# A change to a kernel

A Trainium2 kernel in raw Bass. Each change is traced through the code before it is run; then its result is given, and at the end why.

## The inputs

From the reference program:

~~~python
D_MODEL = 1024
BATCH = 1
SEQ = 256
DEPTH = 2
MEM_LEN = 256
MLA_HEADS = 8
MLA_NOPE_DIM = 64
MLA_ROPE_DIM = 32
MLA_V_DIM = 64
Q_LORA_RANK = 384
KV_LORA_RANK = 256
ROPE_THETA = 10000.0
DIL_HEADS = 8
DIL_HEAD_DIM = 64
DIL_PATTERNS = ((128, 1), (512, 4), (2048, 16))
N_BUCKETS = 32
MAX_DISTANCE = 2048
X_HEADS = 4
X_HEAD_DIM = D_MODEL // X_HEADS
D_FF = 4 * D_MODEL
Q_BLOCK = 128
EPS = 1e-6
MLA_WIDTH = MLA_HEADS * MLA_V_DIM
DIL_WIDTH = DIL_HEADS * DIL_HEAD_DIM
MIX_WIDTH = MLA_WIDTH + DIL_WIDTH
MLA_QK_DIM = MLA_NOPE_DIM + MLA_ROPE_DIM
IN_WIDTH = Q_LORA_RANK + KV_LORA_RANK + MLA_ROPE_DIM + 3 * DIL_WIDTH
DEPTH_2 = 1
D_MIX = D_MODEL
HEAD_DIM = 64
SG_WIDTH = D_MIX // 2
SG_GROUPS = SG_WIDTH // HEAD_DIM
SG_CHUNK = 128
NSA_WIDTH = D_MIX - SG_WIDTH
NSA_HEADS = NSA_WIDTH // HEAD_DIM
NSA_KV_HEADS = 2
NSA_GROUP = NSA_HEADS // NSA_KV_HEADS
KV_WIDTH = NSA_KV_HEADS * HEAD_DIM
N_BRANCH = 3
CMP_BLOCK = 32
CMP_STRIDE = 16
CMP_HIDDEN = 256
SLC_BLOCK = 64
def setup_inputs(seed=0):
    out = dict(first_inputs(seed))
    for name, value in second_inputs(seed + 1).items():
        if name != "x":
            out[name + "_2"] = value
    return out
def setup_inputs(seed=0):
    import zlib
    import numpy as np
    out = dict(_drawn_inputs(seed))
    spreads = {}
    factors = {'norm_mix_g_2': 2.695,
     'sg_ln_g_2': 8.0,
     'sg_ln_b_2': 8.0,
     'sg_b_2': 2.82,
     'q_norm_g_2': 8.0,
     'k_norm_g_2': 8.0,
     'cmp_b1_2': 8.0,
     'cmp_b2_2': 8.0,
     'mix_out_g_2': 3.217,
     'norm_mem_g_2': 8.0,
     'mem_kv_norm_g_2': 8.0,
     'mem_q_norm_g_2': 8.0,
     'mem_k_norm_g_2': 8.0,
     'norm_ffn_g_2': 7.173}
    for name, (base, spread) in spreads.items():
        noise = np.random.default_rng([zlib.crc32(name.encode()), seed]).standard_normal(out[name].shape)
        drawn = base * np.exp(spread * noise) if base else spread * noise
        out[name] = __import__('jax').numpy.asarray(drawn.astype(out[name].dtype))
    for name, factor in factors.items():
        out[name] = (out[name] * factor).astype(out[name].dtype)
    return out
~~~

## The kernel

This version passes the check below. Parts that the changes do not touch are left out, as marked.

~~~python
from contextlib import ExitStack
import numpy as np
import concourse.bass as bass
from concourse import mybir
F32 = mybir.dt.float32
F32R = mybir.dt.float32r
I32 = mybir.dt.int32
ALU = mybir.AluOpType
ACT = mybir.ActivationFunctionType
AX = mybir.AxisListType
P = 128
T = 256
TI = T // P
D = 1024
KD = D // P
# ... lines 16 to 24 left out
HEADS = 8
# ... lines 26 to 29 left out
G_PRE_MIX, G_POST_MIX, G_MEM, G_PRE_X, G_POST_X, G_PRE_MLP, G_POST_MLP, G_Q, G_KV = (
# ... lines 31 to 76 left out
N_MIX, N_MEM, N_KV, N_FFN, N_B1, N_MQ, N_MK, N_SGB, N_Q, N_K, N_B2, N_POS, N_ROWS = (
    0, 8, 16, 24, 32, 36, 37, 38, 46, 47, 50, 52, 84)
N_CMP = 15
GELU_A, GELU_B = 0.044715, (2 / np.pi) ** 0.5
PER = {
    "slab_used": 64, "stat_mm": 7, "kpe_mm": 1, "scores": 16, "p_turned": 16, "pv": 16, "o_turned": 8,
    "first_bank": 5,
    "sumsq": 12,
    "slab_hi": 64, "act_hi": 32, "eps_sq": 3, "square": 24, "root": 7, "c_square": 1, "c_hi": 5, "kpe": 1,
    "v_evac": 6, "probs": 16, "pt_a": 8, "xkv_evac": 8, "o_hi": 8, "a_evac": 12, "h_sq": 16,
    "slab_lo": 64, "act_lo": 32, "rstd": 4, "back_inv": 3, "x_back": 8, "both_roots": 1, "gains": 1, "g_next": 1, "rope_k": 1, "z_evac": 20, "c_norm": 2,
    "c_lo": 5, "biased": 12, "neg_max": 16, "pt_v": 8, "o_evac": 8, "rinv": 8, "o_lo": 8,
    "x_part": 24, "x_new": 24, "up_scaled": 16, "h_lo": 16,
}
# ... lines 91 to 102 stand in the diff
     ("pv", 12), ("pv", 13), ("turn", 14), ("turn", 15), ("ot", 4), ("ot", 5), ("pv", 14), ("pv", 15),
# ... lines 104 to 110 stand in the diff
          ("mem", 2): ("mem2", 2), ("ot", 2): ("ot2", 10), ("slab", 19): ("w0", 2), ("hs", 6): ("hs6", 6),
          ("scores", 12): ("scores12", 14), ("ot", 4): ("ot4", 2), ("slab", 25): ("mo0", 2)}
TE_ORDER_2 = (
    [("pair", 0), ("stat", 0), ("slab", 2), ("slab", 3), ("slab", 4), ("hs", 0), ("sgw", 0), ("sgw", 1),
     ("slab", 5), ("slab", 6), ("hs", 1), ("hs", 2), ("slab", 7), ("cht", 0), ("slab", 8), ("slab", 9), ("cht", 1),
     ("slab", 10), ("hs", 3)]
    + [("scores", u) for u in range(4)] + [("slab", 11), ("slab", 12), ("turn", 0), ("scores", 4), ("turn", 1),
     ("pv", 0), ("scores", 5), ("turn", 2), ("pv", 1), ("slab", 13), ("turn", 3), ("pv", 2), ("turn", 4), ("pv", 3),
     ("slab", 14), ("turn", 5), ("pv", 4), ("pv", 5)]
    + [("vturn", 0), ("cscores", 0), ("cscores", 1)] + [("mem", b) for b in range(4)]
    + [("scores", u) for u in range(6, 10)] + [("slab", 15), ("sgu", 0), ("sgu", 1), ("slab", 16), ("hs", 4), ("hs", 5),
     ("cturn", 0), ("cpv", 0), ("cpv", 1), ("turn", 6), ("scores", 10), ("turn", 7), ("pv", 6), ("scores", 11),
     ("turn", 8), ("pv", 7), ("slab", 17), ("turn", 9), ("pv", 8), ("turn", 10), ("pv", 9), ("turn", 11), ("pv", 10),
     ("pv", 11), ("slab", 18)] + [("ot", b) for b in range(4)]
    + [("slab", s) for s in range(19, 23)] + [("pair", 23), ("stat", 1), ("hs", 6), ("hs", 7)]
    + [("scores", u) for u in range(12, 16)] + [("turn", 12), ("turn", 13), ("pv", 12), ("turn", 14), ("pv", 13),
     ("turn", 15), ("pv", 14), ("pv", 15)] + [("ot", 4), ("ot", 5)]
    + [("slab", 25), ("slab", 26), ("pair", 27), ("stat", 2)] + [("slab", s) for s in range(29, 51)]
    + [("out", 0)] + [("slab", s) for s in range(51, 55)] + [("out", 1)] + [("slab", s) for s in range(55, 59)]
# ... lines 130 to 157 left out
def bank_uses_2():
    uses = []
    for kind, n in TE_ORDER_2:
        if kind == "slab":
            uses += slab_banks_2(n)
        elif kind == "pair":
            uses += slab_banks_2(n) + slab_banks_2(n + 1)
        elif kind == "scores":
            uses.append((f"scores{n}", "biased" if n < 12 else "probs", n + 1))
        elif kind == "turn":
            uses.append((f"turn{n}", *pt_signal(n)))
        elif kind == "pv":
# ... lines 170 to 176 left out
        else:
            signal = {"stat": "root", "sgw": "sgw_evac", "hs": "hs_root", "vturn": "vblk", "cht": "ch_evac",
                      "cscores": "c_biased", "sgu": "sgu_evac", "cturn": "cturn_evac", "ot": "o_lo", "out": "out_evac"}[kind]
# ... lines 180 to 195 left out
def slab_banks(s):
# ... lines 197 to 200 left out
    if s < 9:
        return [(f"z{s}", "v_evac", 2 * (s - 6))]
    if s < 11:
        return [(f"uq{b}", "z_evac", 9 + b) for b in (2 * (s - 9), 2 * (s - 9) + 1)]
    if s == 11:
        return [("uk0", "z_evac", 14), ("uk1", "z_evac", 16), ("uv0", "v_evac", 5), ("uv1", "v_evac", 6)]
# ... lines 207 to 214 left out
def bank_uses():
    uses = []
    for kind, n in TE_ORDER:
        if kind in ("slab", "half"):
# ... lines 219 to 221 left out
        elif kind == "pair":
# ... lines 223 to 225 left out
        elif kind == "kpe":
            uses.append(("kpe", "kpe", 1))
        elif kind == "scores":
            uses.append((f"scores{n}", "biased", n + 1) if n < 12 else (f"scores{n}", "probs", n + 1))
        elif kind == "turn":
            uses.append((f"turn{n}", *pt_signal(n)))
        elif kind == "ot":
            uses.append((f"ot{n}", "o_lo", n + 1))
# ... lines 234 to 252 left out
def build(nc, A, out):
    ctx = ExitStack()
    with ctx:
        def sem(name):
            return ctx.enter_context(nc.semaphore(name))
        def sb(name, shape, dt=F32, on=ctx):
            return on.enter_context(nc.sbuf_tensor(name, shape, dt))
# ... lines 260 to 268 left out
        toep = sb("toep", [P, HEADS, T])
# ... lines 270 to 280 left out
        rstd = sb("rstd", [P, T + TI])
# ... lines 282 to 289 left out
        with early:
# ... lines 291 to 293 left out
            v_dil = sb("v_dil", [P, TI, 512], on=early)
            o_tok = sb("o_tok", [P, TI, 512], on=early)
            o_hi = sb("o_hi", [P, KD, T], F32R, on=early)
# ... lines 297 to 305 left out
        sig = {name: sem(name) for name in PER}
        raw_loaded = [sem(f"raw_loaded{r}") for r in range(RAW)]
        i_load = {n: sem("i_" + n) for n in ("cst", "x", "mem", "gains", "pos", "relb", "rows", "skew", "toep", "gains_2",
# ... lines 309 to 322 left out
        def value(name, layer, n):
            return layer * PER[name] + (n + (PER[name] if name in CREDIT else 0))
# ... lines 325 to 416 left out
        def split_hi(act, layer, s):
            loads = s // RAW + 1 + (second(layer) and s >= 3)
            act.wait_ge(raw_loaded[s % RAW], layer * (16 * 32) + 16 * loads)
            if 64 * layer + s >= RING:
                act.wait_ge(sig["slab_used"], value("slab_used", layer, s - RING + 1))
            pieces = split_views_2 if second(layer) else split_views
            views = pieces(s if s < 64 else 0, w_hi[:, slot(layer, s)], raw[:, s % RAW])
            for n, (d, r) in enumerate(views):
                ins = act.activation(d, r, ACT.Copy)
            ins.then_inc(sig["slab_hi"], 1)
        def split_lo(dve, layer, s):
            dve.wait_ge(sig["slab_hi"], value("slab_hi", layer, s + 1))
            sp = s if s < 64 else 0
            pieces = split_views_2 if second(layer) else split_views
            for (d, r), (h, _) in zip(pieces(sp, w_lo[:, slot(layer, s)], raw[:, s % RAW]),
                                      pieces(sp, w_hi[:, slot(layer, s)], raw[:, s % RAW])):
                ins = dve.tensor_tensor(d, r, h.bitcast(F32), ALU.subtract)
            ins.then_inc(sig["slab_lo"], 1)
# ... lines 435 to 441 left out
        def bank(use, layer=0):
            return banks[(INDEX_2 if second(layer) else INDEX)[use] % N_BANKS]
# ... lines 444 to 464 left out
        def columns_slab(pe, layer, s, o, src_hi, src_lo, ready=None, first=True, last=True):
# ... lines 466 to 474 left out
            ins.then_inc(sig["slab_used"], 1)
        def slab_pair(pe, layer, s, names, ready):
# ... lines 477 to 506 left out
            ins.then_inc(sig["slab_used"], 2)
        def half_slab(pe, layer, s, o, src_hi, src_lo, half):
# ... lines 509 to 517 left out
            if half:
                ins.then_inc(sig["slab_used"], 1)
        def rows_slab(pe, layer, s, o, src_hi, src_lo):
# ... lines 521 to 527 left out
            ins.then_inc(sig["slab_used"], 1)
# ... lines 529 to 544 left out
        latents = vx[:, :, :].rearrange("p i n -> p (i n)").rearrange("p (k t) -> p k t", t=T)
# ... lines 546 to 579 left out
        def _(sp):
            for name in CREDIT:
                sp.sem_inc(sig[name], PER[name])
            sp.dma_start(ident, A["shape_constants"][:, C_IDENT:C_IDENT + P]).then_inc(i_load["ident"], 16)
            sp.dma_start(q_t[:, :, :].rearrange("p a b -> p (a b)").rearrange("p (i n) -> p i n", i=TI),
                         A["x"][0].rearrange("(i p) n -> p i n", p=P)).then_inc(i_load["x"], 16)
            sp.dma_start(k_t[:, :, :].rearrange("p a b -> p (a b)").rearrange("p (i n) -> p i n", i=TI),
                         A["mem"][0].rearrange("(i p) n -> p i n", p=P)).then_inc(i_load["mem"], 16)
# ... lines 588 to 614 left out
        def _(pool):
# ... lines 616 to 631 left out
            pool.dma_start(vx[:, 0, 0:T].bitcast(I32), bass.AP(A["positions"].tensor, 0, [[0, P], [1, T]]))\
                .then_inc(i_load["pos"], 16)
            pool.dma_start(v_mla[0:8, 1, P:3 * P].rearrange("r (l c) -> r l c", l=DEPTH),
                           A["pre_mix_g"].rearrange("l (r c) -> r l c", c=P)).then_inc(i_load["first_gain"], 16)
            pool.dma_start(small[0:32, 0:8], A["rel_bias"]).then_inc(i_load["relb"], 16)
            for name, row in (("pre_mix_g", G_PRE_MIX), ("post_mix_g", G_POST_MIX), ("mem_g", G_MEM),
# ... lines 638 to 641 left out
                pool.dma_start(v_mla[row:row + n, 0, 0:2 * P].rearrange("r (l c) -> r l c", l=DEPTH),
                               A[name].rearrange("l (r c) -> r l c", c=P)).then_inc(i_load["gains"], 16)
            add_squares(0, 0)
            pool.wait_ge(i_evac, 7)
            pool.dma_start(toep_rows, qk_dil[0:HEADS, 0:2, :].rearrange("h a b -> h (a b)"))\
                .then_inc(i_load["rows"], 16)
            pool.wait_ge(i_load["rows"], 16)
            pool.dma_start(toep_skew, bass.AP(toep_rows.tensor, 0, [[512, HEADS], [0, P], [1, 512]]))\
                .then_inc(i_load["skew"], 16)
            pool.wait_ge(i_load["skew"], 16)
            pool.dma_start(toep[:, :, :], bass.AP(toep_skew.tensor, P - 1, [[511, P], [P * 512, HEADS], [1, T]]))\
                .then_inc(i_load["toep"], 16)
# ... lines 654 to 664 left out
            pool.wait_ge(sig["slab_used"], value("slab_used", DEPTH - 1, 64))
# ... lines 666 to 685 left out
        def _(act):
            act.dma_start(cst[:, P:C_END], A["shape_constants"][:, P:C_END]).then_inc(i_load["cst"], 16)
            act.wait_ge(i_clear, 4)
            for row, src in gain_rows_2(A):
# ... lines 690 to 694 left out
                act.dma_start(dst, src).then_inc(i_load["gains_2"], 16)
            act.wait_ge(i_load["mem"], 16)
# ... lines 697 to 699 left out
            act.wait_ge(i_load["cst"], 16)
            act.wait_ge(i_stat, TI)
            act.activation(root[:, 0:TI], row_sum[:, 0:TI], ACT.Sqrt, scale=1.0 / D, bias=eps)\
                .then_inc(i_stat, 1)
            def scaled_hi(layer, first, src, dst, gain, n=8, src_ready=None, square=None, gains=g_cur, k0=0, k1=None):
                for k in range(k0, n if k1 is None else k1):
                    if src_ready is not None:
                        src_ready(k)
                    name = "act_hi" if n == 8 else "c_hi"
                    act.activation(dst[:, k], src[:, k], ACT.Copy, scale=gains[:, gain + k:gain + k + 1])\
                        .then_inc(sig[name], 1)
                    if square is not None and k % 2:
                        if gains is g_cur or gains is g_next:
                            act.activation(qk_dil[:, k - 1:k + 1, :], src[:, k - 1:k + 1], ACT.Square)\
                                .then_inc(sig["square"], 1)
                        else:
                            squares(layer, square, k // 2, src[:, k - 1:k + 1])
                    if square in (2, 4, 6) and (gains is g_cur or gains is g_next) and k == 2:
                        act.activation(eps_tile, branch_root, ACT.Square, scale=(8 * EPS) ** 0.5)\
                            .then_inc(sig["eps_sq"], 1)
# ... lines 720 to 724 left out
            def root_of(layer, stat, use, width, d=D):
                act.wait_ge(sig["stat_mm"], value("stat_mm", layer, stat + 1))
                act.activation(root[:, 0:width], bank(use, layer)[:, 0:width], ACT.Sqrt, scale=1.0 / d, bias=eps)\
                    .then_inc(sig["root"], 1)
            def branch_root_of(layer, stat):
                act.wait_ge(sig["stat_mm"], value("stat_mm", layer, stat + 1))
                act.activation(branch_root, bank(f"stat{stat}", layer)[:, 0:T], ACT.Sqrt, scale=1.0 / D, bias=eps)\
                    .then_inc(sig["root"], 1)
            def x_root_of(layer, stat, use, width):
                act.wait_ge(sig["stat_mm"], value("stat_mm", layer, stat + 1))
                act.activation(root[:, 0:width], bank(use, layer)[:, 0:width], ACT.Sqrt, scale=1.0 / D)\
                    .then_inc(sig["root"], 1)
            def load_table(func):
                act.activation(small[:, 12:13], eps, func)
            def branch_out(layer, norm, first_slab, first, per_bank=1):
                name = {2: "mix", 4: "xo", 6: "down"}[norm]
                pos = {2: 1, 4: 3, 6: 5}[norm]
                for b in range(4):
# ... lines 743 to 746 left out
                    act.wait_ge(sig["slab_used"], value("slab_used", layer, s + per_bank))
                    squares(layer, pos, b, halves(bank(f"{name}{b}")[:, :]))
                    act.activation(qk_dil[:, 2 * b:2 * b + 2, :], halves(bank(f"{name}{b}")[:, :]), ACT.Copy)\
                        .then_inc(sig["a_evac"], 1)
            def exps(layer, u, heads, keys, col, src=None, step=1):
# ... lines 752 to 755 left out
                for h in range(heads):
                    r = w[:, h, :] if src is None else src[:, h, :]
                    c = slice(col + step * h, col + step * h + 1)
                    ins = act.activation(w[:, h, :], r, ACT.Exp, bias=neg_max[:, c], accum_out=row_sum[:, c])
                ins.then_inc(sig["probs"], 1)
            def causal_exps(layer, u):
                i, heads, kt = (unit_2 if second(layer) else unit)(u % 6)
                exps(layer, u, len(heads), P * kt, 16 * (u // 6) + 8 * i + heads[0], step=heads.step)
# ... lines 764 to 770 left out
            def turned_out(layer, u):
                act.wait_ge(sig["p_turned"], value("p_turned", layer, u + 1))
                if u >= PT_RING:
                    act.wait_ge(sig["pv"], value("pv", layer, u - PT_RING + 1))
                act.activation(p_t[:, u % PT_RING, :], bank(f"turn{u}", layer)[:, :], ACT.Copy)\
                    .then_inc(sig["pt_a"], 1)
            def o_part(layer, b, tile0, i):
                act.wait_ge(sig["o_turned"], value("o_turned", layer, b + 1))
                act.activation(o_hi[:, tile0:tile0 + 4, P * i:P * i + P],
                               bank(f"ot{b}", layer)[:, :].rearrange("p (a t) -> p a t", a=4), ACT.Copy)\
                    .then_inc(sig["o_hi"], 1)
            act.wait_ge(i_evac, 5)
            scaled_hi(0, 0, x_t, act_hi, 0, square=0, gains=g_pre[:, 0, :])
            split_hi(act, 0, 0)
            split_hi(act, 0, 1)
            for b in range(4):
                act.wait_ge(i_turned, 6 + b)
                act.activation(mem_t[:, 2 * b:2 * b + 2, :], halves(banks[4 + b][:, :]), ACT.Copy)\
# ... lines 789 to 794 left out
            for layer in range(DEPTH):
                act.wait_ge(sig["gains"], value("gains", layer, 1))
                split_hi(act, layer, 3)
                (x_root_of if layer else root_of)(layer, 0, "stat0", T + TI)
                split_hi(act, layer, 4)
                split_hi(act, layer, 5)
                split_hi(act, layer, 6)
                act.wait_ge(sig["z_evac"], value("z_evac", layer, 4))
                act.activation(kx_t[:, 0:5, :], latents[:, 0:5, :], ACT.Square).then_inc(sig["c_square"], 1)
                act.wait_ge(sig["stat_mm"], value("stat_mm", layer, 2))
                if layer:
                    act.wait_ge(sig["back_inv"], value("back_inv", layer - 1, 3))
                act.activation(root[:, 0:T], bank("stat1")[:, 0:T], ACT.Sqrt, scale=1.0 / Q_RANK, bias=eps)
                act.activation(root[:, T:2 * T], bank("stat1")[:, T:2 * T], ACT.Sqrt, scale=1.0 / KV_RANK,
# ... lines 809 to 861 stand in the diff
                        o_part(layer, 3, 0, 1)
# ... lines 863 to 871 stand in the diff
                          src_ready=lambda k: act.wait_ge(sig["x_new"], value("x_new", layer, k + 1)))
                split_hi(act, layer, 26)
                split_hi(act, layer, 27)
                x_root_of(layer, 3, "stat3", T)
                load_table(ACT.Exp)
                split_hi(act, layer, 28)
                split_hi(act, layer, 29)
                for u in range(12, 16):
                    exps(layer, u, 2, T, 32 + 2 * (u - 12), halves(bank(f"scores{u}")[:, :]))
                    if u == 13:
                        split_hi(act, layer, 30)
                        turned_out(layer, 13)
                load_table(ACT.Sqrt)
                o_part(layer, 4, 0, 0)
                turned_out(layer, 15)
                o_part(layer, 5, 0, 1)
                o_part(layer, 6, 4, 0)
                o_part(layer, 7, 4, 1)
                branch_out(layer, 4, 28, 4)
                branch_root_of(layer, 4)
                scaled_hi(layer, 24, x_t, act_hi, G_PRE_MLP, square=4,
# ... lines 893 to 901 left out
                scaled_hi(layer, 32, x_t, act_hi, 0, square=6, gains=g_next,
# ... lines 903 to 909 left out
            def head_root(n, width, scale, bias):
                act.wait_ge(once["hs_mm"], n + 1)
                act.activation(head_sq[:, n % 2, 0:width], bank(f"hs{n}", DEPTH)[:, 0:width], ACT.Sqrt,
                               scale=scale, bias=bias).then_inc(once["hs_root"], 1)
            def hidden_tanh(kind):
                c = slice(60 * kind, 60 * kind + 60)
                act.wait_ge(once["ch_poly"], kind + 1)
                act.activation(ch_y[:, c], ch_z[:, c], ACT.Tanh, scale=GELU_B).then_inc(once["ch_tanh"], 1)
                act.wait_ge(once["ch_g"], kind + 1)
                act.activation(ch_hi[:, c], ch_z[:, c], ACT.Copy, scale=0.5).then_inc(once["ch_hi"], 1)
            def gelu_in(b):
                dst = (v_dil if b < 2 else vx)[:, :, 256 * (b % 2):256 * (b % 2) + 256]
                act.wait_ge(sig["slab_used"], v2("slab_used", 12 + b))
                for i in range(TI):
                    ins = act.activation(dst[:, i], bank(f"g{b}", DEPTH)[:, T * i:T * i + T], ACT.Copy,
                                         scale=rstd[:, T + i:T + i + 1])
# ... lines 926 to 930 left out
            def gelu_tanh(b):
                act.wait_ge(once["g_poly"], b + 1)
                act.activation(gelu_part[b % 2], gelu_part[b % 2], ACT.Tanh, scale=GELU_B)\
# ... lines 934 to 940 left out
            def ab_root(n):
                act.wait_ge(once["ab_var"], 2 * n + 2)
                c = slice(2 * n, 2 * n + 2)
                act.activation(ab_stat[:, c], ab_stat[:, c], ACT.Sqrt, scale=1.0 / 512, bias=eps)\
# ... lines 945 to 955 left out
            act.activation(mem_stat[:, 0:2], mem_stat[:, 0:2], ACT.Sqrt, scale=1.0 / D, bias=eps)\
                .then_inc(once["mem_root"], 1)
            act.wait_ge(once["cin"], 1)
            act.activation(cin_hi, cin, ACT.Copy).then_inc(once["cin_hi"], 1)
# ... lines 960 to 965 left out
            for n in range(2):
                act.wait_ge(once["sgw_turned"], n + 1)
                act.activation(sg_w[:, 4 * n:4 * n + 4], bank(f"sgw{n}", DEPTH)[:, :].rearrange(
                    "p (g t) -> p g t", g=4), ACT.Copy).then_inc(once["sgw_evac"], 1)
# ... lines 970 to 980 left out
            causal_exps(DEPTH, 0)
            causal_exps(DEPTH, 1)
            act.wait_ge(sig["slab_used"], v2("slab_used", 10))
            act.wait_ge(once["neg_rstd"], 1)
            for i in range(TI):
                ins = act.activation(gates[:, i], bank("gates", DEPTH)[:, 24 * i:24 * i + 24].rearrange(
                    "p (h b) -> p h b", b=3), ACT.Exp, scale=neg_rstd[:, i:i + 1])
            ins.then_inc(once["gate_exp"], 1)
            split_hi(act, DEPTH, 13)
            causal_exps(DEPTH, 2)
            causal_exps(DEPTH, 3)
            split_hi(act, DEPTH, 14)
            gelu_in(0)
            causal_exps(DEPTH, 4)
            turned_out(DEPTH, 1)
            split_hi(act, DEPTH, 15)
            gelu_in(1)
            causal_exps(DEPTH, 5)
            gelu_tanh(0)
            turned_out(DEPTH, 3)
            gelu_tanh(1)
            split_hi(act, DEPTH, 16)
            turned_out(DEPTH, 5)
# ... lines 1004 to 1015 left out
            for v in range(2):
                act.wait_ge(once["c_ready"], v + 1)
                act.activation(c_p[:, v], c_p[:, v], ACT.Exp).then_inc(once["c_exp"], 1)
            act.wait_ge(sig["slab_used"], v2("slab_used", 15))
            for k in range(8):
                act.wait_ge(once["mem_turned"], k // 2 + 1)
                act.activation(act_hi[:, k], bank(f"mem{k // 2}", DEPTH)[:, T * (k % 2):T * (k % 2) + T], ACT.Copy,
                               scale=g_2[:, N_KV + k:N_KV + k + 1]).then_inc(sig["act_hi"], 1)
# ... lines 1024 to 1038 left out
            for n in range(2):
                act.wait_ge(sig["slab_used"], v2("slab_used", 18 + n))
# ... lines 1041 to 1096 left out
        def _(dve):
# ... lines 1098 to 1102 left out
            dve.wait_ge(i_load["cst"], 16)
            dve.wait_ge(i_load["pos"], 16)
# ... lines 1105 to 1135 left out
            def inverse_root(layer, stat, dst, src):
                n = stat + 1 if second(layer) else {0: 1, 1: 2, 3: 3, 5: 4}[stat]
                dve.wait_ge(sig["root"], value("root", layer, stat + 1))
                dve.reciprocal(dst, src).then_inc(sig["rstd"], 1)
                dve.wait_ge(sig["rstd"], value("rstd", layer, n))
# ... lines 1141 to 1146 left out
            def scaled(layer, use, dst, scale, slab=None, cols=None):
                if slab is not None:
                    dve.wait_ge(sig["slab_used"], value("slab_used", layer, slab + 1))
# ... lines 1150 to 1152 left out
            def bias_and_max(layer, u):
                i, heads, kt = (unit_2 if second(layer) else unit)(u % 6)
                n, w, step = len(heads), P * kt, heads.step
                dve.wait_ge(sig["scores"], value("scores", layer, u + 1))
                if u >= P_RING:
                    dve.wait_ge(sig["p_turned"], value("p_turned", layer, u - P_RING + 1))
                dst = probs[:, u % P_RING, :].rearrange("p (h k) -> p h k", k=w)
                if u < 6 and not second(layer):
                    table = toep[:, heads[0]:heads[0] + step * (n - 1) + 1:step, T - w:T]
                else:
                    table = causal[:, T - w:T].unsqueeze(1).broadcast_to([P, n, w])
                dve.tensor_tensor(dst, bank(f"scores{u}", layer)[:, :].rearrange("p (h k) -> p h k", k=w), table,
                                  ALU.add).then_inc(sig["biased"], 1)
                dve.wait_ge(sig["biased"], value("biased", layer, u + 1))
                c = 16 * (u // 6) + 8 * i + heads[0]
                dve.tensor_reduce(neg_max[:, c:c + step * (n - 1) + 1:step], dst, AX.X, ALU.max, negate=True)\
                    .then_inc(sig["neg_max"], 1)
            def turned_out(layer, u):
                dve.wait_ge(sig["p_turned"], value("p_turned", layer, u + 1))
                if u >= PT_RING:
                    dve.wait_ge(sig["pv"], value("pv", layer, u - PT_RING + 1))
                dve.tensor_copy(p_t[:, u % PT_RING, :], bank(f"turn{u}", layer)[:, :]).then_inc(sig["pt_v"], 1)
            def o_out(layer, b, u, col, n):
                dve.wait_ge(sig["probs"], value("probs", layer, u + 1))
                dve.reciprocal(row_inv[:, col:col + n], row_sum[:, col:col + n]).then_inc(sig["rinv"], 1)
                dve.wait_ge(sig["rinv"], value("rinv", layer, b + 1))
                dve.wait_ge(sig["pv"], value("pv", layer, u + 1))
                if b >= TI:
                    dve.wait_ge(sig["o_turned"], value("o_turned", layer, b - TI + 1))
                w = 512 // n
                dve.tensor_tensor(o_tok[:, b % TI, :].rearrange("p (h d) -> p h d", h=n),
                                  bank(f"o{b}", layer)[:, :].rearrange("p (h d) -> p h d", h=n),
                                  row_inv[:, col:col + n].unsqueeze(2).broadcast_to([P, n, w]), ALU.mult)\
                    .then_inc(sig["o_evac"], 1)
            def o_rest(layer, b, tile0, i):
                dve.wait_ge(sig["o_hi"], value("o_hi", layer, b + 1))
                t = slice(P * i, P * i + P)
                dve.tensor_tensor(o_lo[:, tile0:tile0 + 4, t], bank(f"ot{b}", layer)[:, :].rearrange(
                    "p (a t) -> p a t", a=4), o_hi[:, tile0:tile0 + 4, t].bitcast(F32), ALU.subtract)\
# ... lines 1192 to 1217 left out
            def rescaled(layer, norm):
                dve.wait_ge(sig["square"], value("square", layer, 8 * norm + 12))
                for j in range(4):
                    pair = x_t[:, 2 * j:2 * j + 2, :]
                    dve.tensor_tensor(pair, pair, twice(back_scale), ALU.mult).then_inc(sig["x_back"], 1)
                dve.wait_ge(sig["x_back"], value("x_back", layer, 4 * norm + 4))
            def hidden_up(layer, used, split):
                for b in range(17):
                    if b < 16:
                        dve.wait_ge(sig["slab_used"], value("slab_used", layer, used + b))
                        if b >= P_RING:
                            dve.wait_ge(sig["h_sq"], value("h_sq", layer, b - P_RING + 1))
                        dve.scalar_tensor_tensor(halves(probs[:, b % P_RING, :]), halves(bank(f"up{b}", layer)[:, :]),
                                                 0.0, twice(rstd[:, 0:T]), ALU.max, ALU.mult)\
# ... lines 1232 to 1255 left out
            for layer in range(DEPTH):
# ... lines 1257 to 1259 left out
                inverse_root(layer, 0, rstd[:, :], root[:, 0:T + TI])
                dve.tensor_tensor(rope_k[:, :], rope[:, :], rstd[:, 0:T], ALU.mult).then_inc(sig["rope_k"], 1)
                scaled(layer, "z0", latents[:, 0:2, :], 1.0, 0)
                scaled(layer, "z1", latents[:, 2:4, :], 1.0, 1)
                split_lo(dve, layer, 4)
                dve.wait_ge(i_load["rows"], 16)
                scaled(layer, "z2", qk_dil[:, 0:2, :], DIL_SCALE, 2)
                split_lo(dve, layer, 5)
                dve.wait_ge(sig["slab_used"], value("slab_used", layer, 4))
                dve.tensor_tensor(latents[:, 4, :], bank("z3")[:, 0:T], rstd[:, 0:T], ALU.mult)\
                    .then_inc(sig["z_evac"], 1)
                dve.wait_ge(sig["rope_k"], value("rope_k", layer, 1))
                dve.tensor_tensor(latents[:, 5, :], bank("z3")[:, T:2 * T], rope_k[:, :], ALU.mult)\
                    .then_inc(sig["z_evac"], 1)
                split_lo(dve, layer, 6)
                scaled(layer, "z4", qk_dil[:, 2:4, :], DIL_SCALE, 4)
                if layer:
                    dve.wait_ge(sig["z_evac"], value("z_evac", layer, 5))
                    back_inverse(layer - 1, 2)
                split_lo(dve, layer, 7)
                scaled(layer, "z5", qk_dil[:, 4:6, :], 1.0, 5)
                split_lo(dve, layer, 8)
                scaled(layer, "z6", qk_dil[:, 6:8, :], 1.0, 6)
                inverse_root(layer, 1, rstd_c[:, :, :], halves(root[:, 0:2 * T]))
                for n, (a, b) in enumerate(((0, 3), (3, 5))):
# ... lines 1285 to 1295 stand in the diff
                    else:
# ... lines 1297 to 1309 stand in the diff
                o_out(layer, 0, 1, 0, 8)
                for k in range(4):
                    rest(layer, "act_lo", 8 + k + 1, mem_t, G_MEM, act_hi, act_lo)
                query_bank(2)
                query_bank(3)
                turned_out(layer, 4)
                for k in range(4, 8):
                    rest(layer, "act_lo", 8 + k + 1, mem_t, G_MEM, act_hi, act_lo)
                for b in range(2):
                    dve.wait_ge(sig["first_bank"], value("first_bank", layer, 3 + b))
                    for half in range(2):
# ... lines 1321 to 1349 stand in the diff
                split_lo(dve, layer, 22)
                for s in range(23, 26):
                    split_lo(dve, layer, s)
                residual(layer, 2, 0, 0, G_POST_MIX, 16, G_PRE_X)
                split_lo(dve, layer, 26)
                split_lo(dve, layer, 27)
                inverse_root(layer, 3, rstd[:, 0:T], root[:, 0:T])
                def x_query(b):
                    scaled(layer, f"xq{b}", q_t[:, 2 * b:2 * b + 2, :], X_SCALE, 24 + b)
                def x_max(u):
                    dve.wait_ge(sig["scores"], value("scores", layer, u + 1))
                    c = 32 + 2 * (u - 12)
                    dve.tensor_reduce(neg_max[:, c:c + 2], halves(bank(f"scores{u}")[:, :]), AX.X, ALU.max,
                                      negate=True).then_inc(sig["neg_max"], 1)
# ... lines 1364 to 1371 left out
                turned_out(layer, 12)
                x_max(14)
                x_max(15)
                o_out(layer, 4, 12, 32, 2)
                o_out(layer, 5, 13, 34, 2)
                turned_out(layer, 14)
# ... lines 1378 to 1380 left out
                o_out(layer, 6, 14, 36, 2)
                o_out(layer, 7, 15, 38, 2)
# ... lines 1383 to 1390 left out
                inverse_root(layer, 5, rstd[:, 0:T], root[:, 0:T])
# ... lines 1392 to 1416 left out
            def key_value(n):
                dve.wait_ge(sig["slab_used"], v2("slab_used", n + 2))
                b = bank(f"y{n + 1}", DEPTH)
                dve.tensor_tensor(k_t[:, n, :], b[:, 0:T], rstd[:, 0:T], ALU.mult)
                dve.tensor_tensor(v_mla[:, :, P * n:P * n + P], b[:, T:2 * T].rearrange("p (i c) -> p i c", i=TI),
                                  rstd[:, T:T + TI].unsqueeze(2).broadcast_to([P, TI, P]), ALU.mult)\
                    .then_inc(once["y_evac"], 1)
            def queries(n):
                dve.wait_ge(sig["slab_used"], v2("slab_used", n + 4))
                dve.tensor_tensor(q_t[:, 2 * n:2 * n + 2, :], halves(bank(f"y{n + 3}", DEPTH)[:, :]),
                                  twice(rstd[:, 0:T]), ALU.mult).then_inc(once["y_evac"], 1)
            def hidden_rows(kind):
                dve.wait_ge(sig["slab_used"], v2("slab_used", 7 + 2 * kind))
# ... lines 1430 to 1447 left out
            def gelu_poly(b):
                part = gelu_part[b % 2]
                x = (v_dil if b < 2 else vx)[:, :, 256 * (b % 2):256 * (b % 2) + 256]
# ... lines 1451 to 1453 left out
            def gelu_out(b):
                x = (v_dil if b < 2 else vx)[:, :, 256 * (b % 2):256 * (b % 2) + 256]
# ... lines 1456 to 1463 left out
            def attention_out(b):
# ... lines 1465 to 1471 left out
                dve.wait_ge(sig["pv"], v2("pv", u + 1))
# ... lines 1473 to 1475 left out
            def update(b, after, n, done, count):
                pair = x_t[:, 2 * b:2 * b + 2, :]
                if n == 0:
                    dve.tensor_tensor(pair, pair, twice(down_inverse), ALU.mult).then_inc(sig["x_back"], 1)
                    dve.wait_ge(sig["x_back"], v2("x_back", b + 1))
                dve.wait_ge(sig[done], v2(done, count))
                dve.tensor_tensor(pair, halves(bank(after + str(b), DEPTH)[:, :]), pair, ALU.add)\
# ... lines 1483 to 1489 left out
            dve.tensor_scalar(neg_rstd, rstd[:, T:T + TI], -1.0, None, ALU.mult).then_inc(once["neg_rstd"], 1)
            dve.wait_ge(sig["slab_used"], v2("slab_used", 1))
# ... lines 1492 to 1535 left out
            dve.wait_ge(sig["slab_used"], v2("slab_used", 11))
# ... lines 1537 to 1624 left out
            def memory_keys(n):
                dve.wait_ge(sig["slab_used"], v2("slab_used", 16 + n))
# ... lines 1627 to 1650 left out
            def memory_key_norms(n):
                pair = kx_t[:, 2 * n:2 * n + 2, :]
# ... lines 1653 to 1681 left out
            for n in range(2):
                dve.wait_ge(sig["slab_used"], v2("slab_used", 24 + n))
                dve.tensor_tensor(q_t[:, 2 * n:2 * n + 2, :], halves(bank(f"mq{n}", DEPTH)[:, :]),
                                  twice(rstd[:, 0:T]), ALU.mult).then_inc(once["mq_evac"], 1)
            for n in range(2):
                pair = q_t[:, 2 * n:2 * n + 2, :]
                head_norms(6 + n, [(pair, pair, N_MQ, 0, 512)], 512)
            for u in range(12, 16):
                dve.wait_ge(sig["scores"], v2("scores", u + 1))
# ... lines 1691 to 1720 left out
        def _(pe):
# ... lines 1722 to 1728 left out
            pe.wait_ge(i_load["ident"], 16)
            pe.wait_ge(i_load["x"], 16)
            turn_rows(prologue_x, 0)
            pe.wait_ge(i_load["first_gain"], 16)
# ... lines 1733 to 1739 left out
            pe.wait_ge(i_load["gains"], 16 * 9)
# ... lines 1741 to 1743 left out
            pe.wait_ge(i_load["relb"], 16)
            pe.wait_ge(i_load["cst"], 16)
            pe.matmul(banks[1][0:HEADS, :], small[0:33, 0:HEADS], cst[0:33, C_ONEHOT:C_ONEHOT + 512],
                      start=True, stop=True).then_inc(i_turned, 1)
            pe.wait_ge(i_load["gains_2"], 16 * len(gain_rows_2(A)))
# ... lines 1749 to 1798 left out
            def scores(layer, u):
                b = open_bank(pe, layer, f"scores{u}")
                if u < 12:
# ... lines 1802 to 1804 left out
                    if u == 6:
                        pe.wait_ge(sig["z_evac"], value("z_evac", layer, 16))
                        pe.wait_ge(sig["kpe"], value("kpe", layer, 1))
# ... lines 1808 to 1823 left out
                ins.then_inc(sig["scores"], 1)
            def turn(layer, u):
# ... lines 1826 to 1830 left out
            def pv(layer, u):
# ... lines 1832 to 1836 left out
                if u < 12:
                    i, heads, kt = unit(u % 6)
                    if u in (0, 6):
                        pe.wait_ge(sig["v_evac"], value("v_evac", layer, 4 if u == 0 else 6))
# ... lines 1841 to 1851 left out
                ins.then_inc(sig["pv"], 1)
# ... lines 1853 to 1858 left out
            def slab(layer, s):
                names = [u for u, _, _ in slab_banks(s)]
                if s in (9, 10):
# ... lines 1862 to 1874 left out
                    ins.then_inc(sig["slab_used"], 1)
                elif s == 11:
# ... lines 1877 to 1890 left out
                    for i in range(TI):
# ... lines 1892 to 1896 left out
                        ins.then_inc(sig["first_bank"] if i == 0 else sig["slab_used"], 1)
                elif s in (7, 8) or 16 <= s < 20:
                    rows_slab(pe, layer, s, open_bank(pe, layer, names[0]), act_hi, act_lo)
                elif s < 48:
# ... lines 1901 to 1908 left out
                    columns_slab(pe, layer, s, b, *((o_hi, o_lo) if from_o else (act_hi, act_lo)), ready=wait)
# ... lines 1910 to 1915 left out
            def down_slab(layer, s, b, c):
# ... lines 1917 to 1927 left out
                ins.then_inc(sig["slab_used"], 1)
# ... lines 1929 to 1932 left out
            def kpe(layer, _):
                b = open_bank(pe, layer, "kpe")
                pe.wait_ge(sig["z_evac"], value("z_evac", layer, 5))
                pe.matmul(b[:, 0:T], sel, latents[:, 5, :], start=True, stop=True).then_inc(sig["kpe_mm"], 1)
            def pair(layer, s):
# ... lines 1938 to 2021 left out
            def scores_2(u):
# ... lines 2023 to 2038 left out
                ins.then_inc(sig["scores"], 1)
            def pv_2(u):
# ... lines 2041 to 2059 left out
                ins.then_inc(sig["pv"], 1)
# ... lines 2061 to 2079 left out
            def slab_2(s):
                names = [u for u, _, _ in slab_banks_2(s)]
                act_parts, o_parts = (act_hi, act_lo), (o_hi, o_lo)
                if s == 2:
# ... lines 2084 to 2094 left out
                    ins.then_inc(sig["slab_used"], 1)
                elif 5 <= s < 9:
# ... lines 2097 to 2105 left out
                    ins.then_inc(sig["slab_used"], 1)
                elif s == 10:
# ... lines 2108 to 2117 left out
                    ins.then_inc(sig["slab_used"], 1)
                elif s == 9:
# ... lines 2120 to 2128 left out
                    ins.then_inc(sig["slab_used"], 1)
                elif 11 <= s < 15 or 17 <= s < 19:
                    rows_slab(pe, DEPTH, s, open_bank(pe, DEPTH, names[0]), *act_parts)
                elif s in (25, 26):
# ... lines 2133 to 2135 left out
                    for m in range(4):
# ... lines 2137 to 2142 left out
                        if m % 2:
                            ins.then_inc(sig["first_bank" if m == 1 else "slab_used"], 1)
# ... lines 2145 to 2184 left out
~~~

## The check

Each version is built for the chip and then run in the instruction-level simulator with its race detector on. The run must end, and the outputs must be finite and agree with the reference within bounds. A version can fail by a data race, a semaphore race, a deadlock, NaN or inf, wrong values, a read of memory that it has not written, or a refusal by the build. The simulator fills memory that was never written with NaN and refuses most reads of bytes that still belong to an earlier tile. The race detector takes semaphore waits and drains, with what follows from them, as order. Queue order serves between TensorE's matmuls and transposes, except in the row-tile case below; on another engine it does not order a compute instruction's write after an earlier compute instruction's read, whatever the distance. It also counts as data races, when nothing orders them, two engines on one PSUM bank and 32-partition quadrant, reads included; two matmuls from different row tiles of one tiling mode into one bank and quadrant; and two Pool instructions in which different Q7 cores both read or both write the same 16 partitions, the cores being counted from each operand's start partition. A wait on an engine's compute instruction covers its earlier compute instructions. Most reads of SBUF or PSUM bytes last written under another tensor's name are refused, padding included.

## Change 1, to the kernel above

~~~diff
--- before.py
+++ after.py
@@ -91,12 +91,12 @@
 CREDIT = ["slab_lo", "root", "a_evac", "up_scaled", "x_new"]
 TE_ORDER = (
     [("pair", 0), ("stat", 0), ("slab", 2), ("slab", 3), ("slab", 4), ("slab", 5), ("stat", 1),
-     ("slab", 6), ("kpe", 0), ("slab", 7)] + [("scores", u) for u in range(4)] + [("slab", 8), ("slab", 9),
-     ("turn", 0), ("scores", 4), ("turn", 1), ("pv", 0), ("scores", 5), ("turn", 2), ("pv", 1), ("slab", 10),
-     ("turn", 3), ("pv", 2), ("turn", 4), ("pv", 3), ("slab", 11), ("turn", 5), ("pv", 4), ("pv", 5)]
-    + [("scores", u) for u in range(6, 10)] + [("slab", 12), ("ot", 0), ("ot", 1), ("slab", 13), ("slab", 14),
-     ("slab", 15), ("turn", 6), ("scores", 10), ("turn", 7), ("pv", 6), ("scores", 11), ("turn", 8), ("pv", 7),
-     ("slab", 16), ("turn", 9), ("pv", 8), ("turn", 10), ("pv", 9), ("slab", 17), ("turn", 11), ("pv", 10),
+     ("slab", 6), ("kpe", 0), ("slab", 7)] + [("scores", u) for u in range(4)] + [("slab", 8), ("turn", 0), ("turn", 1),
+     ("slab", 9), ("scores", 4), ("pv", 0), ("scores", 5), ("pv", 1), ("turn", 2), ("turn", 3), ("slab", 10),
+     ("pv", 2), ("pv", 3), ("turn", 4), ("turn", 5), ("slab", 11), ("pv", 4), ("pv", 5), ("scores", 6), ("slab", 12)]
+    + [("scores", u) for u in range(7, 10)] + [("ot", 0), ("ot", 1), ("slab", 13), ("slab", 14),
+     ("turn", 6), ("scores", 10), ("turn", 7), ("slab", 15), ("pv", 6), ("pv", 7), ("scores", 11), ("turn", 8),
+     ("turn", 9), ("slab", 16), ("pv", 8), ("pv", 9), ("turn", 10), ("turn", 11), ("slab", 17), ("pv", 10),
      ("pv", 11), ("slab", 18), ("ot", 2), ("ot", 3), ("slab", 19)]
     + [("slab", s) for s in range(20, 24)] + [("stat", 2), ("pair", 24), ("stat", 3), ("slab", 26),
      ("scores", 12), ("scores", 13), ("slab", 27), ("turn", 12), ("turn", 13), ("scores", 14), ("scores", 15),
@@ -104,7 +104,7 @@
      ("half", 28), ("ot", 6), ("ot", 7), ("half", 29), ("rest", 28), ("rest", 29), ("slab", 30), ("slab", 31),
      ("stat", 4), ("pair", 32), ("stat", 5)]
     + [("slab", s) for s in range(34, 64)] + [("stat", 6)])
-WARM = {("pair", 0): ("z0", 4), ("turn", 0): ("turn0", 1), ("pv", 0): ("o0", 1), ("pv", 7): ("xv0", 2), ("pair", 24): ("xq0", 3),
+WARM = {("pair", 0): ("z0", 4), ("pair", 24): ("xq0", 3),
         ("pair", 32): ("up0", 3), }
 WARM_2 = {("pair", 0): ("y0", 4), ("hs", 1): ("hs1", 2), ("cht", 0): ("cht0", 3), ("slab", 9): ("gates", 10), ("slab", 10): ("kc", 4),
           ("hs", 3): ("hs3", 3), ("slab", 11): ("g0", 2), ("pv", 1): ("g2", 3), ("scores", 8): ("scores8", 6),
@@ -809,53 +809,65 @@
                                bias=eps).then_inc(sig["root"], 1)
                 split_hi(act, layer, 7)
                 split_hi(act, layer, 8)
-                act.wait_ge(sig["c_norm"], value("c_norm", layer, 2))
-                scaled_hi(layer, 0, latents, o_hi, G_Q, n=5)
+                load_table(ACT.Exp)
                 act.wait_ge(sig["kpe_mm"], value("kpe_mm", layer, 1))
                 act.activation(k_t[64:P, :, :], bank("kpe")[64:P, 0:T].unsqueeze(1).broadcast_to([64, HEADS, T]),
                                ACT.Copy).then_inc(sig["kpe"], 1)
                 split_hi(act, layer, 9)
-                for u in range(4):
-                    causal_exps(layer, u)
-                    if u in (1, 2):
-                        b = u - 1
-                        act.wait_ge(sig["slab_used"], value("slab_used", layer, 8 + b))
-                        for t in range(TI):
-                            act.activation(v_dil[:, t, T * b:T * b + T], bank(f"z{7 + b}")[:, T * t:T * t + T],
-                                           ACT.Copy, scale=rstd[:, T + t:T + t + 1]).then_inc(sig["v_evac"], 1)
-                        split_hi(act, layer, 10 + b)
+                def values_out(b):
+                    act.wait_ge(sig["slab_used"], value("slab_used", layer, 8 + b))
+                    for t in range(TI):
+                        act.activation(v_dil[:, t, T * b:T * b + T], bank(f"z{7 + b}")[:, T * t:T * t + T],
+                                       ACT.Copy, scale=rstd[:, T + t:T + t + 1]).then_inc(sig["v_evac"], 1)
+                values_out(0)
+                act.wait_ge(sig["c_norm"], value("c_norm", layer, 2))
+                scaled_hi(layer, 0, latents, o_hi, G_Q, n=5)
+                causal_exps(layer, 0)
+                causal_exps(layer, 1)
+                split_hi(act, layer, 10)
+                values_out(1)
                 turned_out(layer, 1)
+                causal_exps(layer, 2)
+                causal_exps(layer, 3)
+                split_hi(act, layer, 11)
                 causal_exps(layer, 4)
+                turned_out(layer, 3)
                 causal_exps(layer, 5)
-                act.wait_ge(sig["slab_used"], value("slab_used", layer, 9))
                 scaled_hi(layer, 8, mem_t, act_hi, G_MEM, k1=4)
-                turned_out(layer, 3)
+                split_hi(act, layer, 12)
                 scaled_hi(layer, 8, mem_t, act_hi, G_MEM, k0=4)
-                split_hi(act, layer, 12)
+                turned_out(layer, 5)
                 split_hi(act, layer, 13)
-                turned_out(layer, 5)
                 for t in range(TI):
                     if t == 0:
                         act.wait_ge(sig["first_bank"], value("first_bank", layer, 5))
+                    else:
+                        act.wait_ge(sig["slab_used"], value("slab_used", layer, 12))
                     act.activation(v_mla[:, t, :], bank(f"uv{t}")[:, :], ACT.Copy).then_inc(sig["v_evac"], 1)
-                split_hi(act, layer, 14)
-                for b in range(4):
-                    causal_exps(layer, 6 + b)
-                    if b == 1:
-                        o_part(layer, 0, 4, 0)
-                        o_part(layer, 1, 4, 1)
-                    if b == 0:
-                        split_hi(act, layer, 15)
+                def memory_keys_out(b):
                     act.wait_ge(sig["slab_used"], value("slab_used", layer, 13 + b))
                     act.activation(kx_t[:, 2 * b:2 * b + 2, :], halves(bank(f"xk{b}")[:, :]), ACT.Copy)\
                         .then_inc(sig["xkv_evac"], 1)
-                    if b in (1, 2):
-                        split_hi(act, layer, 15 + b)
+                causal_exps(layer, 6)
+                split_hi(act, layer, 14)
+                memory_keys_out(0)
+                causal_exps(layer, 7)
+                o_part(layer, 0, 4, 0)
+                o_part(layer, 1, 4, 1)
+                split_hi(act, layer, 15)
+                causal_exps(layer, 8)
+                causal_exps(layer, 9)
+                memory_keys_out(1)
+                split_hi(act, layer, 16)
+                memory_keys_out(2)
+                split_hi(act, layer, 17)
+                turned_out(layer, 7)
                 causal_exps(layer, 10)
-                turned_out(layer, 7)
+                memory_keys_out(3)
+                split_hi(act, layer, 18)
+                turned_out(layer, 9)
                 causal_exps(layer, 11)
                 load_table(ACT.Sqrt)
-                split_hi(act, layer, 18)
                 for b in range(4):
                     if b == 3:
                         o_part(layer, 2, 0, 0)
@@ -863,9 +875,9 @@
                     act.wait_ge(sig["slab_used"], value("slab_used", layer, 17 + b))
                     act.activation(vx[:, :, T * b:T * b + T], halves(bank(f"xv{b}")[:, :]), ACT.Copy)\
                         .then_inc(sig["xkv_evac"], 1)
-                    if b < 2:
-                        turned_out(layer, 9 + 2 * b)
                     split_hi(act, layer, 19 + b)
+                    if b == 0:
+                        turned_out(layer, 11)
                 branch_out(layer, 2, 20, 0)
                 branch_root_of(layer, 2)
                 scaled_hi(layer, 16, x_t, act_hi, G_PRE_X, square=2,
@@ -1285,11 +1297,17 @@
                     dve.tensor_tensor(latents[:, a:b, :], latents[:, a:b, :],
                                       rstd_c[:, n, :].unsqueeze(1).broadcast_to([P, b - a, T]), ALU.mult)\
                         .then_inc(sig["c_norm"], 1)
+                dve.wait_ge(i_load["toep"], 16)
+                bias_and_max(layer, 0)
+                bias_and_max(layer, 1)
+                split_lo(dve, layer, 9)
                 dve.wait_ge(sig["c_norm"], value("c_norm", layer, 2))
                 for k in range(5):
                     rest(layer, "c_lo", k + 1, latents, G_Q, o_hi, o_lo)
-                split_lo(dve, layer, 9)
-                dve.wait_ge(i_load["toep"], 16)
+                bias_and_max(layer, 2)
+                turned_out(layer, 0)
+                bias_and_max(layer, 3)
+                split_lo(dve, layer, 10)
                 def query_bank(b):
                     if b % 2 == 0:
                         dve.wait_ge(sig["first_bank"], value("first_bank", layer, b // 2 + 1))
@@ -1297,13 +1315,9 @@
                         dve.wait_ge(sig["slab_used"], value("slab_used", layer, 10 + b // 2))
                     dve.tensor_tensor(q_t[:, 2 * b:2 * b + 2, :], halves(bank(f"uq{b}")[:, :]), twice(rope_q[:, :]),
                                       ALU.mult).then_inc(sig["z_evac"], 1)
-                for u in range(4):
-                    bias_and_max(layer, u)
-                turned_out(layer, 0)
-                split_lo(dve, layer, 10)
-                bias_and_max(layer, 4)
                 query_bank(0)
                 query_bank(1)
+                bias_and_max(layer, 4)
                 bias_and_max(layer, 5)
                 turned_out(layer, 2)
                 split_lo(dve, layer, 11)
@@ -1321,29 +1335,29 @@
                         src = halves(bank(f"uk{b}")[64 * half:64 * half + 64, :])
                         dst = k_t[0:64, 4 * b:4 * b + 4, :].rearrange("p (m a) t -> p m a t", a=2)[:, :, half, :]
                         dve.tensor_copy(dst, src).then_inc(sig["z_evac"], 1)
+                split_lo(dve, layer, 12)
                 o_out(layer, 1, 5, 8, 8)
-                split_lo(dve, layer, 12)
                 bias_and_max(layer, 6)
                 split_lo(dve, layer, 13)
                 bias_and_max(layer, 7)
                 bias_and_max(layer, 8)
                 split_lo(dve, layer, 14)
+                bias_and_max(layer, 9)
                 o_rest(layer, 0, 4, 0)
                 o_rest(layer, 1, 4, 1)
-                bias_and_max(layer, 9)
                 split_lo(dve, layer, 15)
                 split_lo(dve, layer, 16)
-                split_lo(dve, layer, 17)
                 turned_out(layer, 6)
                 bias_and_max(layer, 10)
+                split_lo(dve, layer, 17)
+                o_out(layer, 2, 7, 16, 8)
                 bias_and_max(layer, 11)
                 turned_out(layer, 8)
-                o_out(layer, 2, 7, 16, 8)
                 split_lo(dve, layer, 18)
                 turned_out(layer, 10)
                 split_lo(dve, layer, 19)
+                o_out(layer, 3, 11, 24, 8)
                 split_lo(dve, layer, 20)
-                o_out(layer, 3, 11, 24, 8)
                 split_lo(dve, layer, 21)
                 o_rest(layer, 2, 0, 0)
                 o_rest(layer, 3, 0, 1)
~~~

### Trace

**Step 1. Hunks in order.**
- `TE_ORDER`: turns, `pv` and slabs 9, 10, 12, 15, 16, 17 move. This renumbers the PSUM banks through `INDEX % N_BANKS`.
- `WARM`: three warm-up entries go (`turn0`, `o0`, `xv0`).
- ACT: `load_table(ACT.Exp)` is added. The `kpe` copy and `values_out(0)` move ahead of the `c_norm` wait. Exps, splits, `turned_out` and mem copies are reordered. A `slab_used` 9 wait goes; a `slab_used` 12 wait is added for `uv1`.
- ACT `xv` loop: `turned_out` 9 moves earlier, and 11 goes into b == 0.
- DVE: the `toep` wait, `bias_and_max` 0 and 1, and `split_lo` 9 move ahead of the five `rest` calls. `turned_out(0)` moves ahead of bias 3, and the query banks ahead of bias 4.
- DVE later: `split_lo` 12 and 17, `bias_and_max` 9, `o_out` 2 and 3 move.

**Step 2. Bank numbers.** Eight banks are taken for `N_BANKS`; its line is left out. Uses: z0 0, z1 1, stat0 2, z2..z5 3..6, stat1 7, z6 8, kpe 9, z7 10, scores0..3 11..14, z8 15, turn0 16, turn1 17, uq0/1 18/19, scores4 20, o0 21, scores5 22, turn2/3 23/24, uq2/3 25/26, o1 27, turn4/5 28/29, uk0/1 30/31, uv0/1 32/33, scores6 34, xk0 35, scores7..9 36..38, ot0/1 39/40, xk1/2 41/42, turn6 43, scores10 44, turn7 45, xk3 46, o2 47, scores11 48, turn8/9 49/50, xv0 51, o3 52, turn10/11 53/54, xv1 55, xv2 56, ot2/3 57/58, xv3 59. The multiset of uses is unchanged, so later numbering stays.

**Step 3. Do signal counts still name the right use?** ACT turns 1, 3, 5, 7, 9, 11 and DVE turns 0, 2, ..., 10 stay ascending. `v_evac` reaches 2 (z7), 4 (z8), 5 and 6 (uv). `z_evac` gives uq 9..12 and uk 13..16. `xkv_evac` runs xk0..3, then xv. `biased` and `o_evac` ascend. Each matches `slab_banks` and `bank_uses` where printed.

**Step 4. Deadlock, first part.** z7 needs root 1. scores0..3 need the z2..z5 copies. z8 needs root 2. turn0 needs z6. turn1 needs `kpe`, copied by ACT before the exps. uq0 needs `v_evac` 2 from `values_out(0)`, which waits only for slab 7. uq1 and scores4 need `biased` 1 and 2. DVE then reaches `split_lo` 9, and ACT has issued split 9 already. The `rest` calls need `c_hi`, behind slab 7 and `c_norm` 2, both earlier. o0 needs `biased` 3 and `v_evac` 4; `values_out(1)` waits for slab 8, ahead of turn0 on PE. scores5 needs `biased` 4. Bias 3 stands behind `turned_out(0)`, needing turn0 and exps 0, both free. No cycle.

**Step 5. Middle part.** turn5 (29) needs o0's `o_evac` 1. `o_out(0)` follows `split_lo` 11 and needs `pv` 2; ACT's split 11 precedes exps 4. uq3 (26) needs query bank 0, which waits on `first_bank` 1. uv1 (33) needs uq2, whose copy waits on slab 10. ACT's mem scaling and split 12 follow exps 5, so the DVE `rest` calls finish. scores6 needs `z_evac` 16, whose banks come from slab 11, earlier on PE. xk0 (35) needs `o_evac` 2, which DVE gives before bias 6. All are met.

**Step 6. Last part.** scores7 and scores8 need turns 4 and 5 copied. ot1 and xk1 need `v_evac` 5 and 6. `o_rest` 0 and 1 come after bias 9, while ACT's `o_part` 0 and 1 follow exps 7. o2 (47) needs `o_lo` 1. turn8 and turn9 need `xkv_evac` 2 and 3; ACT issues both before exps 10. turn11 needs `xkv_evac` 4, behind slab 15. xv1 (55) needs `o_evac` 3, and `o_out(2)` needs `pv` 8. `pv` 11 needs `turned_out(11)`, after xv0 (slab 16) and split 19, both clear. `o_out(3)` follows `split_lo` 19, and ot3 needs it before slab 19, while ACT waits for slab 19 only after `o_part(2)`. Nothing closes a loop.

**Step 7. Ring depths.** `RING`, `RAW`, `P_RING` and `PT_RING` values are left out. With `RING` as small as 2, split 19 asks `slab_used` 18, and slab 17 precedes `pv` 10. With `RAW` 3, split 12 asks for slab 9's low half, done earlier. With `P_RING` 4, bias 10 asks `p_turned` 7; turn6 precedes scores10. With `PT_RING` 2, `turned_out(9)` asks `pv` 8, issued before turn8. At these values each of these four waits has a way forward.

**Step 8. Does `values_out(0)` read `rstd` too early?** It formerly followed exps 1, hence DVE. Now no `c_norm` wait precedes it. ACT had already executed `act.wait_ge(sig["z_evac"], value("z_evac", layer, 4))`, and those DVE copies come after `inverse_root(layer, 0, ...)` in DVE order. That wait covers the reciprocal. Its `v_dil` write is later than the previous layer's `pv` through `slab_used` 8.

**Step 9. Was an accidental cover lost for `uv1`?** Formerly `turned_out(5)` waited for turn5, issued after slab 11. Now turn5 precedes slab 11. The added `act.wait_ge(sig["slab_used"], value("slab_used", layer, 12))` supplies exactly that, since `first_bank` 5 names only uv0.

**Step 10. `act_hi` overwritten by memory.** The explicit `slab_used` 9 wait is gone; `values_out(1)` executes the same wait earlier on ACT. Slab 8 is the last reader of the old content. `act_lo` follows if `rest` waits on `act_hi`; its body is left out and unchanged.

**Step 11. `o_hi` reuse.** Tile 4 of the latents' high part is read by slab 11 and by DVE's `rest`. `o_part(0)` writes tiles 4..7 after `o_turned` 1. ot0 stands after slab 11 on PE, and slab 11 needs the low parts. Ordered.

**Step 12. Early probs writes.** Bias 0 of layer 1 no longer follows `c_hi`. It still follows the `root` waits of that layer, which ACT increments after its last `h_sq` read, and scores0 on PE. Biases 0 and 1 read `toep` after its wait. The split `rest` calls still have their `c_norm` wait.

**Step 13. Moved `kpe` copy and table load.** The copy waits for `kpe_mm`, and PE's earlier scores of the previous layer are before that. `load_table` writes `small[:, 12:13]`; the printed relative-bias matmul reads only columns 0..7. Only Copy activations lie between it and the first Exp. The Trainium skill's ScalarE activation page has the cheap functions in every set, so Copy stays right.

**Step 14. Warm-ups.** The three removed entries carried no printed result. Remaining `xq0` and `up0` keep their places.

**Step 15. Weighing.** No cycle, miscounted signal or uncovered read appears. The riskiest new access is ACT's read of `uv1`, closed by the `slab_used` 12 wait, then the early `rstd` read, closed by `z_evac` 4. What remains is the left-out bodies of `rest`, `turn` and `pv`. The version is expected to pass.

Verdict before the run: it passes the check (chance of passing: 84 in 100).

### Result

The version passed the check. It also gave the right result on a Trainium2 chip.

## Why change 1 passed

A near version failed with a data race:

~~~text
PsumBankConflict: PSUM bank conflict (core 0): Activation READ(bank1) and the earlier PE WRITE(bank1) both use PSUM bank 1, partitions 0-31, and nothing orders them: the earlier instruction is PE instruction #655 and engine Activation is only synchronized with PE instructions through #650.
Prior Instruction I-4843 :  PE Matmult out=[dt.float32@bank1_set:[[512, 128], [1, 512]]] in=[dt.float32r@w_lo_set+5632:[[6144, 128], [1, 512]], dt.float32r@o_hi_set+1152:[[2048, 128], [1, 128]]] start_tensor_calc=False stop_tensor_calc=False tile_size=(128, 128) tile_position=(0, 0) 
[cut]
~~~

From that version to this one:

~~~diff
--- before.py
+++ after.py
@@ -842,4 +842,6 @@
                     if t == 0:
                         act.wait_ge(sig["first_bank"], value("first_bank", layer, 5))
+                    else:
+                        act.wait_ge(sig["slab_used"], value("slab_used", layer, 12))
                     act.activation(v_mla[:, t, :], bank(f"uv{t}")[:, :], ACT.Copy).then_inc(sig["v_evac"], 1)
                 def memory_keys_out(b):
~~~

The easiest place to break was the read of `uv1`. Slab 11 signals `sig["first_bank"] if i == 0 else sig["slab_used"]`, so `first_bank` 5 covers `uv0` only. In the old order `("turn", 5)` stood after `("slab", 11)`, and ACT's `turned_out(layer, 5)` ran before both value copies, so its `p_turned` wait also covered `uv1`. The new order puts `("turn", 5)` ahead of `("slab", 11)`, and that cover goes. The added `else: act.wait_ge(sig["slab_used"], value("slab_used", layer, 12))` replaces it.

The near version lacks only those two lines. Its message has Activation reading bank 1 after PE #655, synchronized only through #650. `uv1` is use 33 in the new order, and 33 % 8 = 1. The matmul reads `o_hi_set+1152` with a row of 2048: 4 × 256 + 128, the second token half of tile 4, which fits slab 11 at `i` = 1. The message does not name `uv1`, so the pair is likely, but the one added wait, which is the only difference, leaves little else.

The deciding rule comes from the check and the message: two engines on one PSUM bank and quadrant need an order. The Trainium skill's PSUM page says TensorE writes beside a ScalarE read there raise `PSUM_COLLISION` on silicon, and that the reader mostly gets wrong data. The near version on a chip: not run.

The trace in hindsight. Step 9 decided it: it found the cover lost with turn5 and the `slab_used` 12 wait that replaces it, which is what the near version's failure shows. The recounted bank uses in step 2 hold, and bank 1 in the message fits its guess of eight banks. Step 7 rested on guessed ring depths, and steps 10 and 12 on left-out bodies of `rest` and on unseen `root` and `h_sq` lines. The pass settles those doubts for this check: no deadlock, and no race over `act_hi`, `probs`, `rstd` or `o_hi` was reported. The correct chip result is separate evidence for the values.

To carry over. When a reordering of TensorE work moves a turn ahead of a slab, list which waits on that turn also covered the slab's banks, and check that each bank signalled in parts has a wait for its own part before it is read.
